# A change to a kernel

A Trainium2 kernel in raw Bass. Each change is traced through the code before it is run; then its result is given, and at the end why.

## The inputs

From the reference program:

~~~python
D_MODEL = 1024
BATCH = 1
SEQ = 512
DEPTH = 1
DEC_BATCH = 8
DEC_SEQ = 1
PAST_LEN = 2048
PAGE_SIZE = 128
RET_HEADS = 4
RET_DK = 128
RET_DV = 128
RET_WIDTH = RET_HEADS * RET_DV
RET_CHUNK = 128
ROPE_BASE = 10000.0
DIFF_HEADS = 4
DIFF_DH = 64
DIFF_DV = 2 * DIFF_DH
DIFF_WIDTH = DIFF_HEADS * DIFF_DV
DIFF_SCALE = DIFF_DH ** -0.5
Q_BLOCK = 128
MIX_WIDTH = RET_WIDTH + DIFF_WIDTH
IN_SIZES = (RET_HEADS * RET_DK, RET_HEADS * RET_DK, RET_WIDTH, RET_WIDTH,
            DIFF_HEADS * 2 * DIFF_DH, DIFF_HEADS * 2 * DIFF_DH, DIFF_WIDTH)
IN_WIDTH = sum(IN_SIZES)
IN_SPLITS = tuple(int(v) for v in np.cumsum(IN_SIZES)[:-1])
N_BUCKETS = 32
MAX_DISTANCE = 128
MEM_LEN = 256
MEM_HEADS = 4
MEM_DH = D_MODEL // MEM_HEADS
PEER_HEADS = 8
N_KEYS = 128
N_EXPERTS = N_KEYS * N_KEYS
PEER_TOPK = 16
PEER_DQ = 256
PEER_DHALF = PEER_DQ // 2
PEER_BLOCK = 128
PEER_V_SCALE = 0.2
EPS = 1e-6
NEG_INF = -1e30
kernel_name = "hybrid_retention_diffattn_peer_step"
~~~

The reference program's inputs, by name, type and shape:

~~~text
x_prompt: float32 [1, 512, 1024]
x_sample: float32 [8, 1, 1024]
mem_prompt: float32 [1, 256, 1024]
cache_diff_k: float32 [1, 160, 128, 4, 2, 64]
cache_diff_v: float32 [1, 160, 128, 4, 128]
page_table: int32 [8, 16]
state_ret: float32 [1, 8, 4, 128, 128]
cache_mem_k: float32 [1, 8, 256, 4, 256]
cache_mem_v: float32 [1, 8, 256, 4, 256]
g_mix: float32 [1, 1024]
w_in: float32 [1, 1024, 3584]
w_out: float32 [1, 1024, 1024]
lam_q1: float32 [1, 64]
lam_k1: float32 [1, 64]
lam_q2: float32 [1, 64]
lam_k2: float32 [1, 64]
rel_bias: float32 [32, 4]
g_cross: float32 [1, 1024]
g_mem: float32 [1, 1024]
w_mq: float32 [1, 1024, 1024]
w_mk: float32 [1, 1024, 1024]
w_mv: float32 [1, 1024, 1024]
w_mo: float32 [1, 1024, 1024]
g_ffn: float32 [1, 1024]
w_pq: float32 [1, 1024, 2048]
sub_keys: float32 [1, 8, 2, 128, 128]
peer_u: float32 [1, 16384, 1024]
peer_v: float32 [1, 16384, 1024]
g_final: float32 [1024]
~~~

## The kernel

This version passes the check below. Parts that the changes do not touch are left out, as marked.

~~~python
from contextlib import ExitStack
import math
import numpy as np
import concourse.bass as bass
from concourse import mybir
F32 = mybir.dt.float32
U32 = mybir.dt.uint32
I32 = mybir.dt.int32
ALU = mybir.AluOpType
ACT = mybir.ActivationFunctionType
AX = mybir.AxisListType
P = 128
D = 1024
KD = D // P
SEQ = 512
NBLK = SEQ // P
DB = 8
NB = NBLK + 1
SMP = NBLK
ROWS = [P] * NBLK + [DB]
TOK = SEQ + DB
MEM = 256
NMEM = MEM // P
H = 4
HC = 2 * H
DH = 64
MDH = D // H
PAGES = 16
PAGE = 128
PAST = PAGES * PAGE
PPG = 4
GRP = PAGES // PPG
TPR = PAGE // 32
NBUCKET = 32
EPS = 1e-6
NEG = -1e30
LAM_INIT = 0.8 - 0.6 * math.exp(-0.0)
SCALE = DH ** -0.5
MSCALE = MDH ** -0.5
PH = 8
NSUB = 2 * PH
NK = 128
TOPK = 16
NSEL = PH * TOPK
NEXP = NK * NK
CHUNK = 8
TL = 640
PIECES = [("ident", 128), ("ones", 128), ("zeros", 128), ("decayT", H * P), ("kdec", H), ("gL", H), ("gam", H),
# ... lines 49 to 51 left out
CO = {}
# ... lines 53 to 56 left out
CW = _o
def shape_constants():
    c = np.zeros((P, CW), np.float32)
    def put(name, value, rows=P):
        o, w = CO[name]
        c[:rows, o:o + w] = np.asarray(value, np.float32).reshape(-1, w)
# ... lines 63 to 96 left out
    def bucket(n):
        n = np.maximum(n, 0)
        me = NBUCKET // 2
        nf = np.maximum(n, 1).astype(np.float32)
        large = me + (np.log(nf / np.float32(me)) / np.float32(math.log(128 / me)) * np.float32(NBUCKET - me)).astype(np.int32)
        return np.where(n < me, n, np.minimum(large, NBUCKET - 1))
# ... lines 103 to 119 left out
LAYOUT = [("const", CW), ("misc", 1088), ("dvs", 1024), ("xtm", 8 * 256), ("xt", 8 * 520), ("w", 2 * 4096), ("r1", 5120), ("r2", 7680),
          ("r3", 2560), ("ring", 3 * 2048), ("s", 1104), ("toe", 2048), ("g", 1024), ("t", 4096)]
BASE = {}
# ... lines 123 to 126 left out
SBW = _o
KEYS_AHEAD = 16
RING = 3
PSUM_TURN, PSUM_JOB = 0, 4
GROUPS = ([0], list(range(1, NB)))
WTILES = ([("w_in", 512 * c, k) for c, k in ((4, "dq"), (5, "dk"), (6, "dv"))]
# ... lines 133 to 137 left out
JOBS = [(t, u) for t, (_, _, k) in enumerate(WTILES) if k[0:2] != "pq"
        for u in (range(NMEM) if k == "mem" else GROUPS[int(k[-1])] if k[-1] in "01" else range(NB))]
BY_DVE = ("rq", "rk", "mix0", "mo0", "mix1", "mo1")
def job_kind(j):
    return WTILES[JOBS[j][0]][2]
def first_job(kind):
    return next(j for j in range(len(JOBS)) if job_kind(j) == kind)
def taken_by(j):
    dve = job_kind(j) in BY_DVE
    return dve, sum((job_kind(i) in BY_DVE) == dve for i in range(j + 1))
TILES = ([("k", b, g) for b in range(DB) for g in range(GRP)] + [("st", b, 0) for b in range(DB)]
         + [("v", b, g) for b in range(DB) for g in range(GRP)])
TILE_BY_DVE = ("k",)
MTILES = [(kind, b) for kind in ("mk", "mv") for b in range(DB)]
def first_tile(kind):
    return next(t for t, w in enumerate(WTILES) if w[2] == kind)
def tile_no(kind, b, g=0):
    return TILES.index((kind, b, g))
def tile_used(n):
    dve = TILES[n][0] in TILE_BY_DVE
    return dve, sum((TILES[i][0] in TILE_BY_DVE) == dve for i in range(n + 1))
SEMS = """head_steps head_gate mtile_in0 mtile_in1 ident_loaded sq_saved const_loaded small_loaded mem_loaded x_loaded
# ... lines 160 to 173 left out
def build(nc, x_prompt, x_sample, mem_prompt, cache_diff_k, cache_diff_v, page_table, state_ret, cache_mem_k,
# ... lines 175 to 178 left out
    with ExitStack() as ctx:
        A = ctx.enter_context(nc.sbuf_tensor("arena", [P, SBW], F32))
        PS = ctx.enter_context(nc.psum_tensor("ps", [P, 8, 512], F32))
        s = {n: ctx.enter_context(nc.semaphore(n)) for n in SEMS}
        def at(region, off, n):
            return A[:, BASE[region] + off:BASE[region] + off + n]
        def const(name):
            return at("const", CO[name][0], CO[name][1])
        small_used = [0]
        def small(n):
            small_used[0] += n
            assert small_used[0] <= 1088
            return at("misc", small_used[0] - n, n)
# ... lines 192 to 196 left out
        XTM = at("xtm", 0, 8 * 256).rearrange("p (k t) -> p k t", k=KD)
        XT = at("xt", 0, 8 * 520).rearrange("p (k t) -> p k t", k=KD)
        W = [at("w", 4096 * i, 4096).rearrange("p (k n) -> p k n", k=KD) for i in range(2)]
        G = at("g", 0, 1024)
        GM = at("t", 0, 1024)
        XN = [at("t", 2048 + 1024 * i, 1024) for i in range(2)]
        X0 = at("r1", 0, 7 * 1024).rearrange("p (u d) -> p u d", u=7)
        DQT = at("r1", 0, H * TOK).rearrange("p (h t) -> p h t", h=H)
        DKT = at("r1", 2560, H * TOK).rearrange("p (h t) -> p h t", h=H)
        HR = at("r1", 0, NB * D).rearrange("p (b d) -> p b d", b=NB)
        DV = at("r2", 0, 2560).rearrange("p (b d) -> p b d", b=NB)
        RK = at("r2", 2560, 2560).rearrange("p (b d) -> p b d", b=NB)
        RG = at("r2", 5120, 2560).rearrange("p (b d) -> p b d", b=NB)
        QR = at("r2", 0, NB * D).rearrange("p (b d) -> p b d", b=NB)
        DIF = at("r3", 0, 2560).rearrange("p (b d) -> p b d", b=NB)
        MSTAGE = [at("r2", 2560 + 512 * i, 512) for i in range(4)]
        SLOT = [at("ring", 2048 * i, 2048) for i in range(RING)]
        S = at("s", 0, 1024)
        TOE = at("toe", 0, 2048).rearrange("p (h c) -> p h c", h=H)
        DVS = at("dvs", 0, 512)
        SRQ, SRK = at("g", 0, 512), at("g", 512, 512)
        SC = [at("t", 1024 * i, 1024).rearrange("p (c n) -> p c n", c=2) for i in range(2)]
        WM = [at("t", 2048 + 512 * i, 512) for i in range(2)]
        WT = [at("t", 3072 + 512 * i, 512) for i in range(2)]
        RQD, RKD = at("t", 0, 512), at("t", 512, 512)
        RSC = at("t", 1024, 512)
        STATE = at("t", 1536, 512)
        ROT_A, ROT_B = at("t", 2048, 512), at("t", 2560, 512)
        KEXP = [at("t", 2048 + 512 * i, 512) for i in range(2)]
        RQM = at("t", 3072, H * DB * DB).rearrange("p (h b j) -> p h b j", h=H, b=DB)
        OM = [at("t", 3072 + 512 * i, 512) for i in range(2)]
        SQ = [at("t", 2048 * i, 2048) for i in range(2)]
# ... lines 229 to 242 left out
        hss = small(NB * 8).rearrange("p (b h) -> p b h", b=NB)
        mdiag = small(64)
        TABB = at("t", 1024, 512).rearrange("p (h m) -> p h m", h=H)
        PTAB = at("t", 1536, DB * PAGES)
        LROW = at("ring", 0, H * TL).rearrange("p (h c) -> p h c", h=H)
        BFULL = at("t", 1536, 128).rearrange("p (x c) -> p x c", x=16)
# ... lines 249 to 261 left out
        TURN = 7
        N_MIX = TURN
        N_EV = {}
# ... lines 265 to 270 left out
        def turn_banks(n):
            return PS[:, 2 * (n % 2):2 * (n % 2) + 2, :].rearrange("p a c -> p (a c)")
        mem_jobs = [j for j in range(len(JOBS)) if job_kind(j) == "mem"]
        extra_jobs = [j for j in range(len(JOBS)) if job_kind(j) in ("mem", "rg")]
        def w_arrived(eng, t):
            eng.wait_ge((s["w_loaded0"], s["w_loaded1"])[t % 2], 16 * (t // 2 + 1))
# ... lines 277 to 279 left out
        def tile_arrived(eng, n):
            eng.wait_ge(tile_in[n % RING], 16 * (n // RING + 1))
        NSTORES = 2 * NB
        MKR = at("t", 0, 2048).rearrange("p (m d) -> p m d", m=NMEM)
        MKT = at("toe", 0, 2048).rearrange("p (k m) -> p k m", k=KD)
        MV = at("r3", 0, 2048).rearrange("p (m d) -> p m d", m=NMEM)
        CE = [at("t", 1024 * i, 1024).rearrange("p (h m) -> p h m", h=H) for i in range(2)]
        CET = [at("t", 2048 + 1024 * i, 1024) for i in range(2)]
        COM = [at("t", 1024 * i, 1024) for i in range(2)]
        CS = at("s", 0, DB * NMEM * H)
# ... lines 290 to 296 left out
        SKR = at("t", 0, 2048).rearrange("p (x d) -> p x d", x=NSUB)
        SKT = at("toe", 0, 2048).rearrange("p (x k) -> p x k", x=NSUB)
        QPT = [at("t", 2048 + TOK * i, TOK) for i in range(2)]
        WORK = at("t", 3200, NB * NK).rearrange("p (b k) -> p b k", b=NB)
        TV = at("r2", 5120, NB * NSUB * TOPK).rearrange("p (b x k) -> p b x k", b=NB, x=NSUB)
        TI = at("r2", 6400, NB * NSUB * TOPK).rearrange("p (b x k) -> p b x k", b=NB, x=NSUB)
        CAND, CAND2 = at("t", 0, 256), at("t", 256, 256)
        HOT = at("t", 512, 512)
        BV, BI = at("t", 1024, TOPK), at("t", 1040, TOPK)
        AF, CF, AU, CU = (at("t", 1056 + TOPK * i, TOPK) for i in range(4))
        TIF, GAC = at("t", 1120, 2 * TOPK), at("t", 1152, 2 * TOPK)
        bsum, bmax = at("t", 1184, PH), at("t", 1192, PH)
        SELECT_LINKS = 12
        IDX = at("const", CW - NB * NSEL, NB * NSEL).rearrange("p (b k) -> p b k", b=NB)
        GATE = at("s", 320, NB * NSEL).rearrange("p (b k) -> p b k", b=NB)
        sidx_row = at("t", 3968, NSEL)
        SIDX, SGATE = at("t", 1200, DB), at("t", 1208, DB)
        sdot, sgl = at("t", 1216, DB), at("t", 1224, DB)
        SWM = at("t", 1232, DB * DB).rearrange("p (b j) -> p b j", b=DB)
        GH, GE, gsum, rgate = at("t", 1344, TOPK), at("t", 1360, TOPK), at("t", 1376, 1), at("t", 1377, 1)
        dots, gl, WCH = small(CHUNK), small(CHUNK), small(CHUNK)
        ICH = [small(CHUNK) for _ in range(2)]
        VSLOT = ([at("const", CO["rot"][0] + 1024 * i, 1024) for i in range(3)] + [at("xtm", 1024 * i, 1024) for i in range(2)]
                 + [at("dvs", 0, 1024)] + [at("ring", 4096 + 1024 * i, 1024) for i in range(2)])
        WSLOT = [at("w", 1024 * i, 1024) for i in range(CHUNK)]
        DIAG = [at("t", 2048 + 128 * i, 128) for i in range(CHUNK)]
        uv_in = ((s["u_in0"], s["u_in1"], s["u_in2"], s["u_in3"], s["u_in4"], s["u_in5"], s["u_in6"], s["u_in7"]),
                 (s["v_in0"], s["v_in1"], s["v_in2"], s["v_in3"], s["v_in4"], s["v_in5"], s["v_in6"], s["v_in7"]))
        NCH = NSEL // CHUNK
        mtile_in = (s["mtile_in0"], s["mtile_in1"])
        def mtile_arrived(eng, n):
            eng.wait_ge(mtile_in[n % 2], 16 * (n // 2 + 1))
        PLACES = ([(("mix", i), n) for i, n in enumerate((0, 1, 0, 1, 0, 1, 1, 0))] + [(("turned keys", 0), 1)]
# ... lines 330 to 335 left out
        HALF_STEPS = 2 * NCH
        def half_steps_at(place):
            before = sum(n for i, (p, n) in enumerate(PLACES) if i < [q for q, _ in PLACES].index(place))
            return range(before, before + dict(PLACES)[place])
# ... lines 340 to 424 left out
            def gather(slot, table, idx):
                return pool.indirect_dma_start(slot, None, table[0], bass.IndirectOffsetOnAxis(idx.bitcast(U32), 0))
# ... lines 427 to 458 left out
        def _(act):
            steps = [0]
            def link(ins):
                steps[0] += 1
                ins.then_inc(s["astep"], 1)
                act.wait_ge(s["astep"], steps[0])
            def sumsq(stage, rows_of, junk):
                if stage == 0:
                    act.wait_ge(s["ss_cleared"], 1)
                last = None
                for u, r, src in rows_of:
                    last = act.activation(junk[0:r, :], src, ACT.Square, accum_out=ss[stage][0:r, u:u + 1])
                    if u < rows_of[-1][0]:
                        link(last)
                last.then_inc(s["sumsq_done"], 1)
                act.wait_ge(s["inv_done"], stage + 1)
                act.activation(rstd[stage], rstd[stage], ACT.Sqrt).then_inc(s["rstd_done"], 1)
            def xt_copy(n, dst, r):
                act.wait_ge(s["turned"], n + 1)
                act.copy(dst, turn_banks(n).rearrange("p (k t) -> p k t", k=KD)[:, :, 0:r]).then_inc(s["xt_done"], 1)
            def xt_block(n, b):
                xt_copy(n, XT[:, :, P * b:P * b + ROWS[b]], ROWS[b])
            def job_rows(j):
                return P if job_kind(j) == "mem" else ROWS[JOBS[j][1]]
            def take(j, dst):
                act.wait_ge(s["job_ready"], j + 1)
                kind = job_kind(j)
                act.activation(dst, PS[0:job_rows(j), PSUM_JOB + j % 2, :], ACT.Silu if kind == "rg" else ACT.Copy
                               ).then_inc(s["job_taken_act"], 1)
# ... lines 488 to 509 left out
            def take_extra(j):
                t, u = JOBS[j]
                if job_kind(j) == "rg":
                    take(j, RG[0:ROWS[u], u, :])
                    return
                name, c0, _ = WTILES[t]
                i = j - mem_jobs[0]
                if i >= 4:
                    act.wait_ge(mem_stored[i % 4], 16 * (i // 4))
                take(j, MSTAGE[i % 4])
                taken(j)
                act.dma_start(mem_out[name][u][:, c0:c0 + 512], MSTAGE[i % 4]).then_inc(mem_stored[i % 4], 16)
            def taken(j):
                act.wait_ge(s["job_taken_act"], taken_by(j)[1])
# ... lines 524 to 533 left out
            for st in range(NBLK * H + 1):
# ... lines 535 to 544 left out
                if st >= 1:
# ... lines 546 to 551 left out
                    if q % H == H - 1:
                        act.wait_ge(s["av_done"], q + 1)
                        act.copy(DIF[:, q // H, :], PS[:, 7, :]).then_inc(s["dif_taken"], 1)
            act.wait_ge(s["rowsT_done"], 3 * NB)
            for b in range(NB):
# ... lines 557 to 562 left out
                n = tile_no("st", b)
                act.wait_ge(s["ns_ready"], b + 1)
                act.dma_start(state_s[0, b].rearrange("h d e -> d h e"),
                              SLOT[n % RING][:, 0:512].rearrange("p (h e) -> p h e", h=H)).then_inc(ns_stored[n % RING], 16)
            act.wait_ge(s["ret_state"], NBLK)
            act.dma_start(state_p[0, 0].rearrange("h d e -> d h e"), STATE.rearrange("p (h e) -> p h e", h=H)
                          ).then_inc(s["state_stored"], 16)
            act.wait_ge(s["hsq_ready"], 1)
            act.activation(hss, hss, ACT.Sqrt).then_inc(s["hrstd_done"], 1)
            for b in range(NB):
                xt_block(N_MIX + b, b)
            junk = PS[:, 6:8, :].rearrange("p a c -> p (a c)")
            def h_rows(blocks):
                return [(b, ROWS[b], HR[0:ROWS[b], b, :]) for b in blocks]
            def peer_half_steps(g, place):
                for n in half_steps_at(place) if g else ():
                    if n % 2:
                        act.wait_ge(s["u_used"], CHUNK * (n // 2 + 2))
                        act.activation(gl, dots, ACT.Gelu).then_inc(s["gelu_done"], 1)
            def gate_exp(b):
                act.wait_ge(s["sarg_ready"], 2 + b + (PH - 1 if b > 1 else 0))
                act.activation(GATE[0:ROWS[b], b, :], GATE[0:ROWS[b], b, :], ACT.Exp).then_inc(s["sexp_done"], 1)
# ... lines 585 to 643 left out
            def chunk(blk, c):
                act.wait_ge(s["u_used"], c * CHUNK + CHUNK * (NCH * blk + 2))
                act.activation(gl, dots, ACT.Gelu).then_inc(s["gelu_done"], 1)
                act.wait_ge(s["weight_ready"], c + (NCH * blk + 1))
                for k in range(CHUNK):
                    act.wait_ge(s["v_used"], c * CHUNK + (CHUNK * NCH * blk + k + 1))
                    act.activation(DIAG[k], ident, ACT.Copy, scale=WCH[:, k:k + 1]).then_inc(s["diag_ready"], 1)
# ... lines 651 to 665 left out
        def _(dve):
            steps = [0]
            def link(ins):
                steps[0] += 1
                ins.then_inc(s["vstep"], 1)
                dve.wait_ge(s["vstep"], steps[0])
            def tt(out, a, b, op):
                return dve.tensor_tensor(out, a, b, op)
            def invert(stage):
                dve.wait_ge(s["sumsq_done"], stage + 1)
                link(dve.tensor_scalar(rstd[stage], ss[stage], 1.0 / D, EPS, ALU.mult, ALU.add))
                dve.reciprocal(rstd[stage], rstd[stage]).then_inc(s["inv_done"], 1)
                dve.wait_ge(s["rstd_done"], stage + 1)
            def normed(stage, u, r, src, gain, dst):
                return dve.scalar_tensor_tensor(out=dst[0:r, :], in0=src, scalar=rstd[stage][0:r, u:u + 1],
                                                in1=gain[0:r, :], op0=ALU.mult, op1=ALU.mult)
            for x in ss:
                dve.memset(x, 1.0)
            dve.memset(hss[:, :, :], 1.0).then_inc(s["ss_cleared"], 1)
            dve.wait_ge(s["ss_cleared"], 1)
            invert(0)
# ... lines 687 to 704 left out
            link(tt(lv[:, :, 0, :], lv[:, :, 0, :], lv[:, :, 1, :], ALU.mult))
            dve.tensor_reduce(lsum, lv[:, :, 0, :], AX.X, ALU.add).then_inc(s["lam_sums"], 1)
            dve.wait_ge(s["lam_exp"], 1)
            dve.scalar_tensor_tensor(out=nlam, in0=lexp[:, 1:2], scalar=-LAM_INIT, in1=lexp[:, 0:1], op0=ALU.add,
# ... lines 709 to 713 left out
            def rows_t(e, dst):
                b = e % NB
                r = ROWS[b]
                dve.wait_ge(s["rows_turned"], e + 1)
                dve.tensor_copy(dst[:, :, P * b:P * b + r],
                                PS[:, e % 4, :].rearrange("p (h t) -> p h t", h=H)[:, :, 0:r]).then_inc(s["rowsT_done"], 1)
            def key_tile(b, g):
                n = tile_no("k", b, g)
                tile_arrived(dve, n)
                dve.wait_ge(s["qb_ready"], b + 1)
                t = SLOT[n % RING].rearrange("p (j x) -> p j x", j=TPR)
                link(tt(t, t, PS[:, 6 + b % 2, :].unsqueeze(1).broadcast_to([P, TPR, 512]), ALU.mult))
                dve.tensor_reduce(S[:, 128 * b + 32 * g:128 * b + 32 * g + 32],
                                  SLOT[n % RING].rearrange("p (x d) -> p x d", d=DH), AX.X, ALU.add).then_inc(s["tile_used_dve"], 1)
            keys = [(b, g) for b in range(DB) for g in range(GRP)]
            dve.wait_ge(s["job_taken_act"], taken_by(first_job("dq") + SMP)[1])
            dve.tensor_copy(SRQ[0:DB, :], RK[0:DB, SMP, :]).then_inc(s["sq_saved"], 1)
            for e in range(NB):
                rows_t(e, DQT)
# ... lines 733 to 741 left out
            for st in range(NBLK * H + 1):
                if st < NBLK * H:
# ... lines 744 to 748 left out
                    dve.scalar_tensor_tensor(out=SC[st % 2][:, :, 0:n], in0=PS[:, b0:b0 + 2, 0:n], scalar=SCALE,
                                             in1=TOE[:, h, 512 - n:512].unsqueeze(1).broadcast_to([P, 2, n]),
                                             op0=ALU.mult, op1=ALU.add).then_inc(s["sc_biased"], 1)
                    dve.wait_ge(s["sc_biased"], st + 1)
                    dve.tensor_reduce(nmx[:, z], SC[st % 2][:, :, 0:n], AX.X, ALU.max, negate=True).then_inc(s["nmax_ready"], 1)
                if st >= 1:
                    q = st - 1
# ... lines 756 to 763 left out
                    dve.scalar_tensor_tensor(out=WM[q % 2][:, 0:n], in0=SC[q % 2][:, 1, 0:n], scalar=zsum[:, z + 1:z + 2],
                                             in1=WM[q % 2][:, 0:n], op0=ALU.mult, op1=ALU.add).then_inc(s["w_ready"], 1)
            def rotary(j, dst, tq):
                b = JOBS[j][1]
# ... lines 768 to 774 left out
                tt(a, src, cos, ALU.mult)
                tt(c, src, sin, ALU.mult).then_inc(s["job_taken_dve"], 1)
                dve.wait_ge(s["job_taken_dve"], taken_by(j)[1])
                a4 = ROT_A[0:r, :].rearrange("p (h c d) -> p h c d", h=H, c=2)
                c4 = ROT_B[0:r, :].rearrange("p (h c d) -> p h c d", h=H, c=2)
                d4 = dst[0:r, b, :].rearrange("p (h c d) -> p h c d", h=H, c=2)
                tt(d4[:, :, 0, :], a4[:, :, 0, :], c4[:, :, 1, :], ALU.subtract)
                tt(d4[:, :, 1, :], a4[:, :, 1, :], c4[:, :, 0, :], ALU.add).then_inc(s["ret_rows"], 1)
            dve.wait_ge(s["new_kv_stored"], 16 * NSTORES)
            done = KEYS_AHEAD
# ... lines 785 to 822 left out
            link(dve.tensor_reduce(mcol[0:64, :], PS[0:64, 0, 0:P], AX.X, ALU.max))
            dve.tensor_scalar(mdiag[0:64, :], ident[0:64, 0:64], mcol[0:64, :], None, ALU.mult).then_inc(s["maxdiag_ready"], 1)
            dve.wait_ge(s["maxbc_ready"], 1)
            mbc = PS[:, 1, 0:64].rearrange("p (b c) -> p b c", b=DB)
            tt(S4, S4, mbc.unsqueeze(2).broadcast_to([P, DB, 16, HC]), ALU.subtract).then_inc(s["s_scored"], 1)
            link(tt(sself_e[0:DB], sself_e[0:DB], mbc[0:DB], ALU.subtract))
            tt(sself_e[0:DB], sself_e[0:DB], dmask[0:DB], ALU.mult).then_inc(s["sarg_ready"], 1)
            dve.wait_ge(s["sexp_done"], 2)
            tt(sself_e[0:DB], sself_e[0:DB], dmask[0:DB], ALU.mult)
            dve.tensor_reduce(esum, S4.rearrange("p b x c -> p b c x"), AX.X, ALU.add).then_inc(s["esum_ready"], 1)
            dve.wait_ge(s["z_ready"], 1)
            link(dve.reciprocal(rz[0:HC, :], PS[0:HC, 0, 0:DB]))
            link(dve.scalar_tensor_tensor(out=coef[0:HC, :], in0=const("odd")[0:HC, :], scalar=nlam[0:HC, :],
                                          in1=const("even")[0:HC, :], op0=ALU.mult, op1=ALU.add))
            link(dve.tensor_scalar(rz[0:HC, :], rz[0:HC, :], coef[0:HC, :], None, ALU.mult))
            tt(cl[0:HC], mask8[0:HC], rz[0:HC, :].unsqueeze(2).broadcast_to([HC, DB, DB]), ALU.mult).then_inc(s["coef_ready"], 1)
            dve.wait_ge(s["rowsT_done"], 20)
            for h in range(H):
                last = tt(RQM[:, h], mask8, DQT[:, h, SEQ:TOK].unsqueeze(2).broadcast_to([P, DB, DB]), ALU.mult)
            last.then_inc(s["rqm_ready"], 1)
            gam4 = const("gam").unsqueeze(2).broadcast_to([P, H, P])
            for b in range(DB):
                n = tile_no("st", b)
                if b >= 2:
                    dve.wait_ge(s["outer_ready"], b - 1)
                dve.tensor_scalar(KEXP[b % 2][0:DB, :], RK[0:DB, SMP, :], dmask[0:DB, b, 0:1], None, ALU.mult
                                  ).then_inc(s["kexp_ready"], 1)
                tile_arrived(dve, n)
                st = SLOT[n % RING][:, 0:512]
                link(tt(st.rearrange("p (h e) -> p h e", h=H), st.rearrange("p (h e) -> p h e", h=H), gam4, ALU.mult))
                dve.wait_ge(s["outer_ready"], b + 1)
                tt(st, st, PS[:, 2 + b % 2, :], ALU.add).then_inc(s["ns_ready"], 1)
            dve.wait_ge(s["tile_used_pe"], DB)
            dve.tensor_copy(RK[0:DB, SMP, :], PS[0:DB, 7, :]).then_inc(s["ret_rows"], 1)
            gl4 = const("gL").unsqueeze(2).broadcast_to([P, H, P])
            for i in range(NBLK):
# ... lines 859 to 862 left out
                tt(RKD.rearrange("p (h d) -> p h d", h=H), RK[:, i, :].rearrange("p (h d) -> p h d", h=H),
                   const("kdec").unsqueeze(2).broadcast_to([P, H, P]), ALU.mult).then_inc(s["rqd_ready"], 1)
                dve.wait_ge(s["ret_scores"], i + 1)
                tt(RSC, PS[:, 0, :], const("decayT"), ALU.mult).then_inc(s["ret_sc_ready"], 1)
# ... lines 867 to 869 left out
                if i == 0:
                    dve.tensor_copy(STATE, PS[:, 3, :]).then_inc(s["ret_state"], 1)
                else:
                    link(tt(STATE.rearrange("p (h e) -> p h e", h=H), STATE.rearrange("p (h e) -> p h e", h=H), gl4, ALU.mult))
                    tt(STATE, STATE, PS[:, 3, :], ALU.add).then_inc(s["ret_state"], 1)
                dve.wait_ge(s["ret_state"], i + 1)
            for b in range(DB):
                dve.wait_ge(s["pv_done"], b + 1)
                if b == 0:
                    dve.wait_ge(s["tile_used_pe"], DB)
                if b >= 2:
                    dve.wait_ge(s["dif_row_ready"], b - 1)
                tt(OM[b % 2][0:HC, :], PS[0:HC, 4 + b % 2, :], const("hmask")[0:HC, :], ALU.mult).then_inc(s["om_ready"], 1)
            dve.wait_ge(s["dif_row_ready"], DB)
            link(dve.tensor_copy(DIF[0:DB, SMP, :], PS[0:DB, 6, :]))
            dve.wait_ge(s["state_stored"], 16)
            for r, b0, b1 in ((P, 0, NBLK), (DB, SMP, NB)):
                w = 512 * (b1 - b0)
                for i, src in ((0, RK), (1, DIF)):
                    last = tt(SQ[i][0:r, 0:w].rearrange("p (b d) -> p b d", b=b1 - b0), src[0:r, b0:b1, :], src[0:r, b0:b1, :], ALU.mult)
                link(last)
                for i in range(2):
                    last = dve.tensor_reduce(hss[0:r, b0:b1, H * i:H * i + H],
                                             SQ[i][0:r, 0:w].rearrange("p (b h d) -> p b h d", b=b1 - b0, h=H), AX.X, ALU.add)
                link(last)
            link(dve.tensor_scalar(hss, hss, 1.0 / P, EPS, ALU.mult, ALU.add))
            dve.reciprocal(hss, hss).then_inc(s["hsq_ready"], 1)
            dve.wait_ge(s["hrstd_done"], 1)
            link(dve.tensor_scalar(hss[:, :, H:2 * H], hss[:, :, H:2 * H], 1.0 - LAM_INIT, None, ALU.mult))
            for b in range(NB):
                r = ROWS[b]
                def heads(x):
                    return x[0:r, b, :].rearrange("p (h d) -> p h d", h=H)
                link(tt(heads(RK), heads(RK), hss[0:r, b, 0:H].unsqueeze(2).broadcast_to([r, H, P]), ALU.mult))
                tt(RK[0:r, b, :], RK[0:r, b, :], RG[0:r, b, :], ALU.mult)
                tt(heads(DIF), heads(DIF), hss[0:r, b, H:2 * H].unsqueeze(2).broadcast_to([r, H, P]), ALU.mult
                   ).then_inc(s["mix_ready"], 1)
            def residual(kind, g):
                for i, j in enumerate(j for j in range(len(JOBS)) if job_kind(j) == kind + str(g)):
                    t, b = JOBS[j]
                    c0, r = WTILES[t][1], ROWS[b]
                    dve.wait_ge(s["job_ready"], j + 1)
                    tt(HR[0:r, b, c0:c0 + 512], HR[0:r, b, c0:c0 + 512], PS[0:r, PSUM_JOB + j % 2, :], ALU.add
                       ).then_inc(s["job_taken_dve"], 1)
                    peer_half_steps(g, (kind, i))
            def peer_half_steps(g, place):
                for n in half_steps_at(place) if g else ():
# ... lines 917 to 922 left out
                    else:
# ... lines 924 to 926 left out
                        for k in range(CHUNK):
                            dve.wait_ge(uv_in[1][k], 16 * (c + 1))
                            dve.wait_ge(s["v_used"], CHUNK * (c + 1) + k)
                            dve.scalar_tensor_tensor(out=HR[:, 0, :], in0=VSLOT[k], scalar=WCH[:, k:k + 1], in1=HR[:, 0, :],
                                                     op0=ALU.mult, op1=ALU.add).then_inc(s["v_used"], 1)
            def scores_of(x, b):
                r = ROWS[b]
                if b == SMP:
                    return PS[0:r, 2 * (x % 2) + 1, 0:NK]
                return PS[0:r, 2 * (x % 2), NK * b:NK * b + NK]
            TVF = TV.rearrange("p b x k -> p b (x k)")
            TIFB = TI.rearrange("p b x k -> p b (x k)")
# ... lines 939 to 941 left out
                def slink(ins, alone=False):
                    k[0] += 1
                    steps, before = (s["head_steps"], 0) if order == 1 else (s["select_steps"], order - (order > 1))
                    ins.then_inc(steps, 1)
                    dve.wait_ge(steps, h * SELECT_LINKS + (PH * SELECT_LINKS * before + k[0]))
                    if alone:
                        dve.nop(nofuse=True)
# ... lines 949 to 979 left out
            def gates(order, b):
                r = ROWS[b]
                gate3 = GATE[0:r, b, :].rearrange("p (h k) -> p h k", h=PH)
                link(dve.tensor_copy(bmax[0:r], gate3[:, :, 0]))
                tt(gate3, gate3, bmax[0:r].unsqueeze(2).broadcast_to([r, PH, TOPK]), ALU.subtract).then_inc(s["sarg_ready"], 1)
                dve.wait_ge(s["sexp_done"], 3 + order + (PH - 1 if order > 1 else 0))
                link(dve.tensor_reduce(bsum[0:r], gate3, AX.X, ALU.add))
                link(dve.reciprocal(bsum[0:r], bsum[0:r]))
                tt(gate3, gate3, bsum[0:r].unsqueeze(2).broadcast_to([r, PH, TOPK]), ALU.mult).then_inc(s["sel_ready"], 1)
            dve.wait_ge(s["x_again"], 32)
            for g, blocks in enumerate(GROUPS):
# ... lines 991 to 1004 left out
                for st in prompt + [prompt[-1] + 1]:
                    if st in prompt:
                        z = slice(H * (st % 2), H * (st % 2) + H)
                        dve.wait_ge(s["cs_ready"], st + 1)
                        link(dve.tensor_reduce(cneg[:, z], PS[:, 2 * (st % 2):2 * (st % 2) + 2, :].rearrange("p a (c m) -> p (a c) m", c=2),
                                               AX.X, ALU.max, negate=True))
                        dve.tensor_scalar(cneg[:, z], cneg[:, z], MSCALE, None, ALU.mult).then_inc(s["cmax_ready"], 1)
                    if st > prompt[0]:
                        q = st - 1
# ... lines 1014 to 1016 left out
                        tt(QR[:, q, :].rearrange("p (h d) -> p h d", h=H),
                           PS[:, 6:8, :].rearrange("p a (c d) -> p (a c) d", c=2),
                           csum[:, z].unsqueeze(2).broadcast_to([P, H, MDH]), ALU.mult).then_inc(s["co_taken"], 1)
                    peer_half_steps(g, ("cross", st))
                if g:
# ... lines 1022 to 1034 left out
                    link(dve.tensor_reduce(cmx[0:32, :], PS[0:32, 4, 0:P], AX.X, ALU.max))
                    dve.tensor_scalar(cmd[0:32, :], ident[0:32, 0:32], cmx[0:32, :], None, ALU.mult).then_inc(s["cmaxdiag_ready"], 1)
                    dve.wait_ge(s["cmaxbc_ready"], 1)
                    tt(CS4, CS4, PS[:, 5, 0:32].rearrange("p (b h) -> p b h", b=DB).unsqueeze(2).broadcast_to([P, DB, NMEM, H]),
# ... lines 1039 to 1098 left out
            def add_expert_rows(b):
                banks = 6 if b == SMP else 2 * (b % 2)
                r = ROWS[b]
                dve.wait_ge(s["v_used"], CHUNK * (NCH * min(b + 1, NBLK) + 1 + (b == SMP)))
                tt(HR[0:r, b, :], HR[0:r, b, :], PS[0:r, banks:banks + 2, :].rearrange("p a c -> p (a c)"), ALU.add
                   ).then_inc(s["y_ready"], 1)
            def dot_products(blk, c, h2):
                for k in range(CHUNK):
                    dve.wait_ge(uv_in[0][k], h2 * 32 + 16 * (NCH * blk + c + 1))
                    dve.tensor_tensor_reduce(WSLOT[k], WSLOT[k], QR[:, blk, :], 1.0, 0.0, ALU.mult, ALU.add,
                                             dots[:, k:k + 1]).then_inc(s["u_used"], 1)
            def weights_wanted(blk, c, h2):
                dve.wait_ge(s["gelu_done"], h2 * 2 + (NCH * blk + c + 1))
                dve.wait_ge(s["v_used"], h2 * (2 * CHUNK) + CHUNK * (NCH * blk + c + 1))
# ... lines 1113 to 1162 left out
        def _(pe):
            def turn(n, chunks, r):
                if n >= 2:
                    pe.wait_ge(s["xt_done"], n - 1)
                tb = turn_banks(n)
                for k, c in enumerate(chunks):
                    last = pe.transpose(tb[:, P * k:P * k + r], c, ident[0:r, 0:r])
                last.then_inc(s["turned"], 1)
            def pieces(row, r):
                return [row[0:r, P * k:P * k + P] for k in range(row.shape[-1] // P)]
            pe.wait_ge(s["ident_loaded"], 16)
# ... lines 1174 to 1192 left out
            def job(j):
                t, u = JOBS[j]
                r = P if job_kind(j) == "mem" else ROWS[u]
                xt = XTM if job_kind(j) == "mem" else XT
                w_arrived(pe, t)
                if j >= 2:
                    dve, c = taken_by(j - 2)
                    pe.wait_ge(s["job_taken_dve"] if dve else s["job_taken_act"], c)
                for k in range(KD):
                    last = pe.matmul(PS[0:r, PSUM_JOB + j % 2, :], xt[:, k, P * u:P * u + r], W[t % 2][:, k, :],
                                     start=(k == 0), stop=(k == KD - 1))
                last.then_inc(s["job_ready"], 1)
            def jobs(kind, between=None):
                done = [j for j in range(len(JOBS)) if job_kind(j) == kind]
                for j in done:
                    job(j)
                    if between:
                        between(j - done[0])
            def rows_turn(e, row, b, ready, count):
                r = ROWS[b]
                pe.wait_ge(ready, count)
                if e >= 4:
                    pe.wait_ge(s["rowsT_done"], e - 3)
                for h in range(H):
                    last = pe.transpose(PS[:, e % 4, P * h:P * h + r], row[0:r, P * h:P * h + P], ident[0:r, 0:r])
                last.then_inc(s["rows_turned"], 1)
            def query_bc(b):
                if b >= 2:
                    pe.wait_ge(s["tile_used_dve"], GRP * (b - 1))
                pe.matmul(PS[:, 6 + b % 2, :], sel[0:DB, b, :], SRQ[0:DB, :], start=True, stop=True).then_inc(s["qb_ready"], 1)
# ... lines 1223 to 1285 left out
                last = pe.matmul(PS[0:HC, 0, b:b + 1], sself_e[0:DB, b, :], ones[0:DB, 0:1], start=False, stop=True)
            last.then_inc(s["z_ready"], 1)
            pe.wait_ge(s["tile_used_dve"], GRP * DB)
            pe.wait_ge(s["job_taken_act"], taken_by(first_job("rv") + SMP)[1])
            pe.wait_ge(s["rqm_ready"], 1)
            pe.matmul(PS[0:DB, 7, :], zeros[:, 0:DB], const("decayT"), start=True, stop=False, skip_group_check=True)
            for b in range(DB):
                pe.wait_ge(s["kexp_ready"], b + 1)
                if b >= 2:
                    pe.wait_ge(s["ns_ready"], b - 1)
                for h in range(H):
                    last = pe.matmul(PS[:, 2 + b % 2, P * h:P * h + P], KEXP[b % 2][0:DB, P * h:P * h + P],
                                     DV[0:DB, SMP, P * h:P * h + P], start=True, stop=True)
                last.then_inc(s["outer_ready"], 1)
                pe.wait_ge(s["ns_ready"], b + 1)
                n = tile_no("st", b)
                for h in range(H):
                    last = pe.matmul(PS[0:DB, 7, P * h:P * h + P], RQM[:, h, b, :], SLOT[n % RING][:, P * h:P * h + P],
                                     start=False, stop=(b == DB - 1 and h == H - 1), skip_group_check=True)
                last.then_inc(s["tile_used_pe"], 1)
            pe.wait_ge(s["coef_ready"], 1)
# ... lines 1307 to 1326 left out
                last.then_inc(s["ret_out"], 1)
            pe.matmul(PS[0:DB, 6, :], zeros[:, 0:DB], const("decayT"), start=True, stop=False, skip_group_check=True)
            def weigh(b):
                pe.wait_ge(s["om_ready"], b + 1)
                pe.matmul(PS[0:DB, 6, :], cl[0:HC, b, :], OM[b % 2][0:HC, :], start=False, stop=(b == DB - 1),
                          skip_group_check=True).then_inc(s["dif_row_ready"], 1)
            for b in range(DB):
                if b >= 2:
                    pe.wait_ge(s["om_ready"], b - 1)
                for g in range(GRP):
                    n = tile_no("v", b, g)
                    tile_arrived(pe, n)
                    for j in range(TPR):
                        c0 = 128 * b + 32 * g + 8 * j
                        last = pe.matmul(PS[0:HC, 4 + b % 2, :], S[:, c0:c0 + HC], SLOT[n % RING][:, 512 * j:512 * j + 512],
                                         start=(g == 0 and j == 0), stop=False)
                    last.then_inc(s["tile_used_pe"], 1)
                pe.matmul(PS[0:HC, 4 + b % 2, :], sself_e[0:DB, b, :], DVS[0:DB, :], start=False, stop=True
                          ).then_inc(s["pv_done"], 1)
                if b >= 1:
                    weigh(b - 1)
            weigh(DB - 1)
            for b in range(NB):
                pe.wait_ge(s["mix_ready"], b + 1)
                r = ROWS[b]
                turn(N_MIX + b, pieces(RK[:, b, :], r) + pieces(DIF[:, b, :], r), r)
            def xt_ready(n):
                pe.wait_ge(s["xt_done"], n)
            xt_ready(N_MIX + NB)
            for g, blocks in enumerate(GROUPS):
                prompt = [b for b in blocks if b != SMP]
                jobs(f"mix{g}")
                pe.wait_ge(s["mkr_loaded"], 16 * (g + 1))
                if g:
                    pe.wait_ge(s["rs_taken"], NSUB)
                for e in range(4):
                    for k in range(2):
                        for m in range(NMEM):
                            last = pe.transpose(PS[:, e, MEM * k + P * m:MEM * k + P * m + P],
# ... lines 1366 to 1427 left out
                    def cweigh(b):
                        pe.wait_ge(s["com_ready"], b + 1)
                        for i in range(2):
                            last = pe.matmul(PS[0:DB, 6 + i, :], ccl[0:H, b, :], COM[b % 2][0:H, 512 * i:512 * i + 512],
                                             start=False, stop=(b == DB - 1), skip_group_check=True)
                        last.then_inc(s["crow_ready"], 1)
# ... lines 1434 to 1464 left out
                def router_scores(x):
                    pe.wait_ge(s["rqp_taken"], NSUB * g + x + 1)
                    if NSUB * g + x >= 2:
                        pe.wait_ge(s["rs_taken"], NSUB * g + x - 1)
                    for b in blocks:
                        r = ROWS[b]
                        last = pe.matmul(PS[0:r, 2 * (x % 2) + (b == SMP), (0 if b == SMP else NK * b):(NK if b == SMP else NK * b + NK)],
                                         QPT[x % 2][:, P * b - first:P * b - first + r], SKT[:, x, :], start=True, stop=True)
                    last.then_inc(s["rs_ready"], 1)
# ... lines 1474 to 1485 left out
            def open_group(bank, r):
                for i in range(2):
                    last = pe.matmul(PS[0:r, bank + i, :], zeros[:, 0:r], const("decayT"), start=True, stop=False, skip_group_check=True)
                return last
# ... lines 1490 to 1524 left out
_INS = ["x_prompt", "x_sample", "mem_prompt", "cache_diff_k", "cache_diff_v", "page_table", "state_ret", "cache_mem_k",
        "cache_mem_v", "g_mix", "w_in", "w_out", "lam_q1", "lam_k1", "lam_q2", "lam_k2", "rel_bias", "g_cross", "g_mem",
        "w_mq", "w_mk", "w_mv", "w_mo", "g_ffn", "w_pq", "sub_keys", "peer_u", "peer_v", "g_final"]
_OUTS = [(1, SEQ, D), (DB, 1, D), (1, 1, SEQ, H, 2, DH), (1, 1, SEQ, H, 2 * DH), (1, 1, H, P, P), (1, 1, MEM, H, MDH),
         (1, 1, MEM, H, MDH), (1, DB, 1, H, 2, DH), (1, DB, 1, H, 2 * DH), (1, DB, H, P, P)]
def kernel(**inputs):
# ... lines 1531 to 1534 left out
    for name in _INS:
        a = np.ascontiguousarray(inputs[name])
        arrays[f"in_{name}"] = a
        args.append(nc.dram_tensor(f"in_{name}", a.shape, mybir.dt.from_np(a.dtype), kind="ExternalInput").ap())
    arrays["in_consts"] = shape_constants()
    args.append(nc.dram_tensor("in_consts", (P, CW), F32, kind="ExternalInput").ap())
    args.append(nc.dram_tensor("bias_lines", (H * P * TL,), F32, kind="Internal").ap())
    for i, shape in enumerate(_OUTS):
        args.append(nc.dram_tensor(f"out_{i}", shape, F32, kind="ExternalOutput").ap())
# ... lines 1544 to 1547 left out
~~~

## The check

Each version is built for the chip and then run in the instruction-level simulator with its race detector on. The run must end, and the outputs must be finite and agree with the reference within bounds. A version can fail by a data race, a semaphore race, a deadlock, NaN or inf, wrong values, a read of memory that it has not written, or a refusal by the build. The simulator fills memory that was never written with NaN and refuses most reads of bytes that still belong to an earlier tile. The race detector takes semaphore waits and drains, with what follows from them, as order. Queue order serves between TensorE's matmuls and transposes, except in the row-tile case below; on another engine it does not order a compute instruction's write after an earlier compute instruction's read, whatever the distance. It also counts as data races, when nothing orders them, two engines on one PSUM bank and 32-partition quadrant, reads included; two matmuls from different row tiles of one tiling mode into one bank and quadrant; and two Pool instructions in which different Q7 cores both read or both write the same 16 partitions, the cores being counted from each operand's start partition. A wait on an engine's compute instruction covers its earlier compute instructions. Most reads of SBUF or PSUM bytes last written under another tensor's name are refused, padding included.

## Change 1, to the kernel above

~~~diff
--- before.py
+++ after.py
@@ -567,10 +567,11 @@
             act.wait_ge(s["ret_state"], NBLK)
             act.dma_start(state_p[0, 0].rearrange("h d e -> d h e"), STATE.rearrange("p (h e) -> p h e", h=H)
                           ).then_inc(s["state_stored"], 16)
-            act.wait_ge(s["hsq_ready"], 1)
-            act.activation(hss, hss, ACT.Sqrt).then_inc(s["hrstd_done"], 1)
-            for b in range(NB):
-                xt_block(N_MIX + b, b)
+            for n, (b0, b1) in enumerate(((0, NBLK), (SMP, NB))):
+                act.wait_ge(s["hsq_ready"], n + 1)
+                act.activation(hss[:, b0:b1, :], hss[:, b0:b1, :], ACT.Sqrt).then_inc(s["hrstd_done"], 1)
+                for b in range(b0, b1):
+                    xt_block(N_MIX + b, b)
             junk = PS[:, 6:8, :].rearrange("p a c -> p (a c)")
             def h_rows(blocks):
                 return [(b, ROWS[b], HR[0:ROWS[b], b, :]) for b in blocks]
@@ -841,12 +842,16 @@
                 last = tt(RQM[:, h], mask8, DQT[:, h, SEQ:TOK].unsqueeze(2).broadcast_to([P, DB, DB]), ALU.mult)
             last.then_inc(s["rqm_ready"], 1)
             gam4 = const("gam").unsqueeze(2).broadcast_to([P, H, P])
-            for b in range(DB):
-                n = tile_no("st", b)
+            def one_key(b):
                 if b >= 2:
                     dve.wait_ge(s["outer_ready"], b - 1)
                 dve.tensor_scalar(KEXP[b % 2][0:DB, :], RK[0:DB, SMP, :], dmask[0:DB, b, 0:1], None, ALU.mult
                                   ).then_inc(s["kexp_ready"], 1)
+            one_key(0)
+            for b in range(DB):
+                n = tile_no("st", b)
+                if b < DB - 1:
+                    one_key(b + 1)
                 tile_arrived(dve, n)
                 st = SLOT[n % RING][:, 0:512]
                 link(tt(st.rearrange("p (h e) -> p h e", h=H), st.rearrange("p (h e) -> p h e", h=H), gam4, ALU.mult))
@@ -873,6 +878,29 @@
                     link(tt(STATE.rearrange("p (h e) -> p h e", h=H), STATE.rearrange("p (h e) -> p h e", h=H), gl4, ALU.mult))
                     tt(STATE, STATE, PS[:, 3, :], ALU.add).then_inc(s["ret_state"], 1)
                 dve.wait_ge(s["ret_state"], i + 1)
+            def head_norm(b0, b1, squares):
+                r, w = ROWS[b0], 512 * (b1 - b0)
+                for sq, src in zip(squares, (RK, DIF)):
+                    last = tt(sq[0:r, 0:w].rearrange("p (b d) -> p b d", b=b1 - b0), src[0:r, b0:b1, :], src[0:r, b0:b1, :], ALU.mult)
+                link(last)
+                for i, sq in enumerate(squares):
+                    last = dve.tensor_reduce(hss[0:r, b0:b1, H * i:H * i + H],
+                                             sq[0:r, 0:w].rearrange("p (b h d) -> p b h d", b=b1 - b0, h=H), AX.X, ALU.add)
+                link(last)
+                part = hss[:, b0:b1, :]
+                link(dve.tensor_scalar(part, part, 1.0 / P, EPS, ALU.mult, ALU.add))
+                dve.reciprocal(part, part).then_inc(s["hsq_ready"], 1)
+                dve.wait_ge(s["hrstd_done"], 1 + (b0 == SMP))
+                link(dve.tensor_scalar(hss[:, b0:b1, H:2 * H], hss[:, b0:b1, H:2 * H], 1.0 - LAM_INIT, None, ALU.mult))
+                for b in range(b0, b1):
+                    def heads(x):
+                        return x[0:r, b, :].rearrange("p (h d) -> p h d", h=H)
+                    link(tt(heads(RK), heads(RK), hss[0:r, b, 0:H].unsqueeze(2).broadcast_to([r, H, P]), ALU.mult))
+                    tt(RK[0:r, b, :], RK[0:r, b, :], RG[0:r, b, :], ALU.mult)
+                    tt(heads(DIF), heads(DIF), hss[0:r, b, H:2 * H].unsqueeze(2).broadcast_to([r, H, P]), ALU.mult
+                       ).then_inc(s["mix_ready"], 1)
+            dve.wait_ge(s["state_stored"], 16)
+            head_norm(0, NBLK, SQ)
             for b in range(DB):
                 dve.wait_ge(s["pv_done"], b + 1)
                 if b == 0:
@@ -882,28 +910,7 @@
                 tt(OM[b % 2][0:HC, :], PS[0:HC, 4 + b % 2, :], const("hmask")[0:HC, :], ALU.mult).then_inc(s["om_ready"], 1)
             dve.wait_ge(s["dif_row_ready"], DB)
             link(dve.tensor_copy(DIF[0:DB, SMP, :], PS[0:DB, 6, :]))
-            dve.wait_ge(s["state_stored"], 16)
-            for r, b0, b1 in ((P, 0, NBLK), (DB, SMP, NB)):
-                w = 512 * (b1 - b0)
-                for i, src in ((0, RK), (1, DIF)):
-                    last = tt(SQ[i][0:r, 0:w].rearrange("p (b d) -> p b d", b=b1 - b0), src[0:r, b0:b1, :], src[0:r, b0:b1, :], ALU.mult)
-                link(last)
-                for i in range(2):
-                    last = dve.tensor_reduce(hss[0:r, b0:b1, H * i:H * i + H],
-                                             SQ[i][0:r, 0:w].rearrange("p (b h d) -> p b h d", b=b1 - b0, h=H), AX.X, ALU.add)
-                link(last)
-            link(dve.tensor_scalar(hss, hss, 1.0 / P, EPS, ALU.mult, ALU.add))
-            dve.reciprocal(hss, hss).then_inc(s["hsq_ready"], 1)
-            dve.wait_ge(s["hrstd_done"], 1)
-            link(dve.tensor_scalar(hss[:, :, H:2 * H], hss[:, :, H:2 * H], 1.0 - LAM_INIT, None, ALU.mult))
-            for b in range(NB):
-                r = ROWS[b]
-                def heads(x):
-                    return x[0:r, b, :].rearrange("p (h d) -> p h d", h=H)
-                link(tt(heads(RK), heads(RK), hss[0:r, b, 0:H].unsqueeze(2).broadcast_to([r, H, P]), ALU.mult))
-                tt(RK[0:r, b, :], RK[0:r, b, :], RG[0:r, b, :], ALU.mult)
-                tt(heads(DIF), heads(DIF), hss[0:r, b, H:2 * H].unsqueeze(2).broadcast_to([r, H, P]), ALU.mult
-                   ).then_inc(s["mix_ready"], 1)
+            head_norm(SMP, NB, (at("t", 2048, 512), at("t", 2560, 512)))
             def residual(kind, g):
                 for i, j in enumerate(j for j in range(len(JOBS)) if job_kind(j) == kind + str(g)):
                     t, b = JOBS[j]
@@ -1289,7 +1296,7 @@
             pe.wait_ge(s["job_taken_act"], taken_by(first_job("rv") + SMP)[1])
             pe.wait_ge(s["rqm_ready"], 1)
             pe.matmul(PS[0:DB, 7, :], zeros[:, 0:DB], const("decayT"), start=True, stop=False, skip_group_check=True)
-            for b in range(DB):
+            def outer(b):
                 pe.wait_ge(s["kexp_ready"], b + 1)
                 if b >= 2:
                     pe.wait_ge(s["ns_ready"], b - 1)
@@ -1297,6 +1304,10 @@
                     last = pe.matmul(PS[:, 2 + b % 2, P * h:P * h + P], KEXP[b % 2][0:DB, P * h:P * h + P],
                                      DV[0:DB, SMP, P * h:P * h + P], start=True, stop=True)
                 last.then_inc(s["outer_ready"], 1)
+            outer(0)
+            for b in range(DB):
+                if b < DB - 1:
+                    outer(b + 1)
                 pe.wait_ge(s["ns_ready"], b + 1)
                 n = tile_no("st", b)
                 for h in range(H):
@@ -1330,6 +1341,9 @@
                 pe.wait_ge(s["om_ready"], b + 1)
                 pe.matmul(PS[0:DB, 6, :], cl[0:HC, b, :], OM[b % 2][0:HC, :], start=False, stop=(b == DB - 1),
                           skip_group_check=True).then_inc(s["dif_row_ready"], 1)
+            def mixed_turn(b):
+                pe.wait_ge(s["mix_ready"], b + 1)
+                turn(N_MIX + b, pieces(RK[:, b, :], ROWS[b]) + pieces(DIF[:, b, :], ROWS[b]), ROWS[b])
             for b in range(DB):
                 if b >= 2:
                     pe.wait_ge(s["om_ready"], b - 1)
@@ -1345,17 +1359,17 @@
                           ).then_inc(s["pv_done"], 1)
                 if b >= 1:
                     weigh(b - 1)
+                if b >= DB - NBLK:
+                    mixed_turn(b - DB + NBLK)
             weigh(DB - 1)
-            for b in range(NB):
-                pe.wait_ge(s["mix_ready"], b + 1)
-                r = ROWS[b]
-                turn(N_MIX + b, pieces(RK[:, b, :], r) + pieces(DIF[:, b, :], r), r)
             def xt_ready(n):
                 pe.wait_ge(s["xt_done"], n)
-            xt_ready(N_MIX + NB)
+            xt_ready(N_MIX + 1)
             for g, blocks in enumerate(GROUPS):
                 prompt = [b for b in blocks if b != SMP]
                 jobs(f"mix{g}")
+                if g == 0:
+                    mixed_turn(SMP)
                 pe.wait_ge(s["mkr_loaded"], 16 * (g + 1))
                 if g:
                     pe.wait_ge(s["rs_taken"], NSUB)
~~~

### Trace

1. The hunks, in order.
- ACT tail: one `Sqrt` over `hss` becomes two, on blocks 0..3 and block 4. Each waits `hsq_ready` n+1, increments `hrstd_done`, and is followed by its own `xt_block` calls.
- DVE state loop: `one_key` writes `KEXP` one trip ahead.
- DVE `head_norm`: blocks 0..3 are done before the `OM` loop with `SQ`. Block 4 is done after it with squares at `t` 2048 and 2560.
- DVE removal: the joint norm goes, and its `state_stored` wait moves up.
- PE: `outer` runs one trip ahead, into banks 2 and 3.
- PE: `mixed_turn(0..3)` is placed inside the value loop at b = 4..7.
- PE: `xt_ready(N_MIX + NB)` becomes `xt_ready(N_MIX + 1)`, and `mixed_turn(SMP)` follows `jobs("mix0")`.

2. Can the two `hss` halves collide? The DVE memsets all of `hss` to 1.0 at the start, so every partition and column is written. The first pass touches blocks 0..3 only: reduces, link, `tensor_scalar`, link, `reciprocal` increments `hsq_ready` to 1, the ACT square root raises `hrstd_done` to 1, and the DVE waits for 1. The second pass raises both to 2. Waits and increments match: `1 + (b0 == SMP)` gives 1 and then 2. Each semaphore has a single incrementing engine.

3. The key lookahead. `one_key(0)` and `one_key(1)` fill `KEXP[0]` and `KEXP[1]`. At b=1, `one_key(2)` waits `outer_ready` 1, so `outer(0)` has finished with `KEXP[0]`. At b=6, `one_key(7)` waits 6, which `outer(5)` supplies, and it used `KEXP[1]`. On the PE, `outer(2)` writes bank 2 after `ns_ready` 1, when the DVE has added bank 2 for b=0. `outer(7)` writes bank 3 after `ns_ready` 6, when b=5 is done. Is there a cycle? DVE trip b needs `outer_ready` b+1. The PE issues `outer(b)` in its trip b-1, before that trip's wait for `ns_ready` b. Each side needs only earlier work of the other.

4. `SQ` covers `t` 0..4095 and is now written before the value loop. Who might still read there? `KEXP` and `RQM` were read by PE instructions covered by the DVE wait on `tile_used_pe` DB. `STATE` is being stored by DMA; the moved `dve.wait_ge(s["state_stored"], 16)` still precedes the squares. `RQD`, `RKD` and `RSC` are read by PE matmuls, each trip ending with `last.then_inc(s["ret_out"], 1)`. The DVE lines that take the output and state are left out in part, so no fault can be read into them.

5. Inputs of the first norm. `RK` blocks 0..3 are retention outputs by the DVE, written within each trip, and `dve.wait_ge(s["ret_state"], i + 1)` covers its earlier instructions. `DIF` blocks 0..3 come from ACT copies ahead of ACT's later exponentials, and `sexp_done` 2 was waited for. `RG` is taken by ACT before its square root; `hrstd_done` 1 covers it. None of these relied on the `pv_done` waits that now come later.

6. `OM` at `t` 3072 and 3584 overlaps `SQ[1]`. The DVE's reads of `SQ[1]` are followed by a link before the first `OM` write. The block 4 squares at 2048..3071 miss `OM`, and also miss `MKR` at 0..2047.

7. Turns in the value loop. With `N_MIX` = 7, blocks 0..4 are turns 7..11, in banks 2-3, 0-1, 2-3, 0-1, 2-3. The value loop uses banks 4, 5 and 6, so the banks are disjoint. At b=4, turn 7 waits `mix_ready` 1, which the DVE gave before the `OM` loop. At b=6, turn 9 waits `xt_done` 8, which ACT raises after `turned` 8. ACT reaches `hsq_ready` 2 after `xt_done` 11. The DVE gives it after `dif_row_ready` 8, which needs nothing from ACT's second pass. No cycle appears.

8. `jobs("mix0")` covers block 0 alone, since `GROUPS[0]` is [0]. It reads `XT` columns 0..127, and `xt_ready(8)` covers that copy. Its jobs use banks 4 and 5.

9. `mixed_turn(SMP)` is turn 11, with banks `2 * (11 % 2)` = 2 and 3, partitions 0..127 of the transposed data. It waits `mix_ready` 5 and `xt_done` 10. Is bank pair 0-1 (turn 10) free afterwards? `mix_ready` 5 follows `hrstd_done` 2, whose square root ACT issues after `xt_block(10, 3)`. So `xt_done` 11 is implied, and banks 0-1 are free.

10. What protects banks 2-3 after turn 11? ACT's reader is `act.copy(dst, turn_banks(n)...)` with n=11, after `turned` 12, raising `xt_done` to 12. The PE's next statements are `pe.wait_ge(s["mkr_loaded"], 16 * (g + 1))`, then for g=0 no `rs_taken` wait, then `pe.transpose(PS[:, e, ...` for e in 0..3. At e=2 and e=3 these write banks 2 and 3. The old code had waited `xt_ready(12)` before group 0, so that copy was over. The new `xt_ready(8)` covers only turn 7, and turn 11's own wait reaches 10.

11. Could `mkr_loaded` carry the order? The DMA issuer's lines are left out. `MKR` occupies `t` 0..2047, whose former user is the DVE's squares. Moving block 4's squares to 2048 and above is consistent with a load released at the first `hsq_ready`, though the print does not prove it. Even a release by `mix_ready` or `turned` would say nothing of ACT's copy of turn 11. Only a wait on `xt_done` 12 or something after it would, and the destination gives no need for one.

12. Would it be flagged? ACT reading bank 2 or 3 while the PE writes it is two engines on one bank and quadrant, besides overwriting the bytes being copied. The Trainium skill's PSUM page says a TensorE write beside a ScalarE read of one bank and quadrant raises a collision, without arbitration. PE queue order orders turn 11 before the transposes, but not ACT's read in between.

13. Does mix1 later see `XT` block 4? From turn 13 on, the later turns in group 0 order that copy through `xt_done`, but the lines are partly unseen. It does not repair step 10, since the memory key transposes come first.

14. Weighing: the lookahead, both norms and the early turns close. The gap left is the `MKR` transposes into banks 2-3, with no printed wait for ACT's turn 11 copy. No earlier deadlock or build refusal was found. The forecast is a data race on those PSUM banks; the remaining doubt is the unseen issuer of the `MKR` load.

Verdict before the run: it fails with a data race (chance of passing: 14 in 100).

### Result

The version failed with a data race.

~~~text
PsumBankConflict: PSUM bank conflict (core 0): Activation READ(ps) and the earlier PE WRITE(ps) both use PSUM bank 2, partitions 0-31, and nothing orders them: the earlier instruction is PE instruction #970 and engine Activation is only synchronized with PE instructions through #958.
Prior Instruction I-6817 :  PE Matmult out=[dt.float32@ps_set+1408:[[4096, 128], [1, 128]]] in=[dt.float32@arena_set:[[53103, 128], [1, 128]], dt.float32@arena_set+50671:[[53103, 128], [1, 128]]] start_tensor_calc=True stop_tensor_calc=True is_transpose=True tile_size=(128, 128) tile_position=(0, 0)  update:S[mkr_turned]++1
Current Instruction I-1761 : ACT TensorCopy wait:S[turned]>=12 out=[dt.float32@arena_set+11487:[[53103, 128], [520, 8], [1, 8]]] in=[dt.float32@ps_set+1024:[[4096, 128], [128, 8], [1, 8]]]  update:S[xt_done]++1
~~~

## Trying a fix

Step 10 found it. PE #970, updating `mkr_turned`, starts at 1408 = 1024 + 384: the e=2, k=1, m=1 transpose in bank 2. Activation, synchronized through #958, reads from 1024 after `turned` 12. A wait for `xt_done` 12 after `mixed_turn(SMP)` keeps `jobs("mix0")` early.

~~~diff
--- before.py
+++ after.py
@@ -1371,4 +1371,5 @@
                 if g == 0:
                     mixed_turn(SMP)
+                    xt_ready(N_MIX + NB)
                 pe.wait_ge(s["mkr_loaded"], 16 * (g + 1))
                 if g:
~~~

`N_MIX + NB` is 12, the count that ACT reaches with turn 11's copy, so every memory key transpose then follows the reads of banks 0 to 3, and mix1 finds `XT` whole. The copy needs `turned` 12, already issued, and `hsq_ready` 2, which needs nothing later from PE, so no cycle appears. The doubt left is in the omitted DMA issuers, whose release counts may meet the earlier first norm. Chance of passing: 86 in 100.

The patched version passed the check.

The run confirms that the wait closes the reported race and that no deadlock or other failure follows in the simulator; the patched version was not run on a chip. The patch cures the fault and keeps `jobs("mix0")` ahead of turn 11. It gives up the overlap of turn 11's copy with the e=0 and e=1 transposes in banks 0 and 1. A wait just before e=2 could keep that (not run).

## Why change 1 failed

The deciding rule is in the check and on the Trainium skill's PSUM page: accesses by two engines to one bank and quadrant must be ordered. ScalarE's wait on `turned` orders its copy after the turn, not before the next writer of the banks. Before the change, `xt_ready(N_MIX + NB)` ahead of the group loop supplied that order. The page says the hardware does not arbitrate, so a chip can raise `PSUM_COLLISION` or copy key data into `XT` (not run).

The trace in hindsight. The forecast was right, and step 10 decided it. The result settles the doubt of step 11: whatever releases the `MKR` load, it does not order ScalarE's copy of turn 11 before the transposes. Step 5 leaned on left-out lines for the retention outputs in `RK`, for the place of ACT's exponentials after the printed copies into `DIF`, and for where ACT takes `RG`; step 4 leaned on left-out output lines. The patched version's pass shows that no race was reported there in the simulator.

To carry over. When a wait for all PSUM copies is lowered and a later turn is moved behind it, list the next writer of that turn's banks and check that it is still ordered after that turn's own copy, by its own wait or through other waits, and not only after an earlier copy.
